# A change to a kernel

A Trainium2 kernel in Tile for eight cores. Each change is traced through the code before it is run; then its result is given, and at the end why.

## The inputs

From the reference program:

~~~python
D_MODEL = 2048
BATCH = 1
SEQ = 512
DEPTH = 1
CTX_LEN = 256
GRID_W = 64
ROPE_BASE = 10000.0
EPS = 1e-6
NEG = -1e30
BLOCK = 128
MLA_HEADS = 8
MLA_NOPE = 128
MLA_ROPE = 64
MLA_V = 128
MLA_Q_RANK = 512
MLA_KV_RANK = 512
MLA_WIDTH = MLA_HEADS * MLA_V
SWA_HEADS = 16
SWA_KV_HEADS = 4
SWA_GROUP = SWA_HEADS // SWA_KV_HEADS
SWA_HEAD_DIM = 64
SWA_WIDTH = SWA_HEADS * SWA_HEAD_DIM
SWA_KV_WIDTH = SWA_KV_HEADS * SWA_HEAD_DIM
WINDOW = 128
IN_SPLITS = (MLA_Q_RANK, MLA_KV_RANK, MLA_ROPE, MLA_WIDTH,
             SWA_WIDTH, SWA_KV_WIDTH, SWA_KV_WIDTH, SWA_WIDTH,
             D_MODEL, D_MODEL)
IN_WIDTH = 512 + 512 + 64 + 1024 + 1024 + 256 + 256 + 1024 + 2 * D_MODEL
kernel_name = "hybrid_mla_swa_sink_gated_dit_block"
_drawn_inputs = setup_float32
def setup_float32(seed: int = 0) -> dict:
    key = jax.random.key(0)
    ks = jax.random.split(key, 20)
    D = D_MODEL
    def nrm(k, shape, fan_in):
        return jax.random.normal(k, shape, jnp.float32) * (fan_in ** -0.5)
    return {
        "x": jax.random.normal(ks[0], (BATCH, SEQ, D), jnp.float32),
        "c": jax.random.normal(ks[1], (BATCH, D), jnp.float32),
        "ctx": jax.random.normal(ks[2], (BATCH, CTX_LEN, D), jnp.float32),
        "c_ctx": jax.random.normal(ks[3], (D,), jnp.float32),
        "w_ada": nrm(ks[4], (DEPTH, D, 3 * D), D),
        "b_ada": 0.02 * jax.random.normal(ks[5], (DEPTH, 3 * D), jnp.float32),
        "norm_g": 1.0 + 0.02 * jax.random.normal(ks[6], (DEPTH, D), jnp.float32),
        "w_in": nrm(ks[7], (DEPTH, D, IN_WIDTH), D),
        "b_in": 0.02 * jax.random.normal(ks[8], (DEPTH, IN_WIDTH), jnp.float32),
        "q_norm_g": 1.0 + 0.02 * jax.random.normal(ks[9], (DEPTH, MLA_Q_RANK), jnp.float32),
        "kv_norm_g": 1.0 + 0.02 * jax.random.normal(ks[10], (DEPTH, MLA_KV_RANK), jnp.float32),
        "w_uq": nrm(ks[11], (DEPTH, MLA_Q_RANK, MLA_HEADS * (MLA_NOPE + MLA_ROPE)), MLA_Q_RANK),
        "w_ukv": nrm(ks[12], (DEPTH, MLA_KV_RANK, MLA_HEADS * (MLA_NOPE + MLA_V)), MLA_KV_RANK),
        "sink": jax.random.normal(ks[13], (DEPTH, SWA_HEADS), jnp.float32),
        "w_branch_a": nrm(ks[14], (DEPTH, MLA_WIDTH, D), MLA_WIDTH),
        "w_branch_b": nrm(ks[15], (DEPTH, SWA_WIDTH, D), SWA_WIDTH),
        "w_out": nrm(ks[16], (DEPTH, D, D), D),
        "final_g": 1.0 + 0.02 * jax.random.normal(ks[17], (D,), jnp.float32),
    }
def setup_float32(seed=0):
    import zlib
    import numpy as np
    out = dict(_drawn_inputs(seed))
    spreads = {}
    factors = {'b_ada': 5.177,
     'norm_g': 8.0,
     'b_in': 7.587,
     'q_norm_g': 8.0,
     'kv_norm_g': 8.0,
     'sink': 8.0,
     'final_g': 2.826}
    for name, (base, spread) in spreads.items():
        noise = np.random.default_rng([zlib.crc32(name.encode()), seed]).standard_normal(out[name].shape)
        drawn = base * np.exp(spread * noise) if base else spread * noise
        out[name] = __import__('jax').numpy.asarray(drawn.astype(out[name].dtype))
    for name, factor in factors.items():
        out[name] = (out[name] * factor).astype(out[name].dtype)
    return out
def setup_inputs():
    return {k: jnp.asarray(v).astype(jnp.bfloat16) for k, v in setup_float32(0).items()}
~~~

## The kernel

This version passes the check below.

~~~python
import numpy as np
import ml_dtypes
from concourse import mybir, bass
ALL = ("core_a", "core_b", "hbm")
G = [list(range(8))]
bf = mybir.dt.bfloat16
hf = mybir.dt.float16
f32 = mybir.dt.float32
AF = mybir.ActivationFunctionType
OP = mybir.AluOpType
AX = mybir.AxisListType
EPS = 1e-6
NP, KV = 2048, 512
def input_shard_spec():
    return {
        "x": (None, None, ALL),
        "ctx": (None, None, ALL),
        "norm_g": (None, ALL),
        "w_uq": (None, None, ALL),
        "w_ukv": (None, None, ALL),
        "sink": (None, ALL),
        "w_branch_a": (None, None, ALL),
        "w_branch_b": (None, None, ALL),
        "w_out": (None, None, ALL),
        "final_g": (ALL,),
    }
def _tables():
    n = np.arange(16, dtype=np.float32)
    inv = (10000.0 ** (-n / 16)).astype(np.float32)
    s = np.arange(512)
    pos = [(s // 64).astype(np.float32), (s % 64).astype(np.float32)]
    cos = np.zeros((128, 512), np.float32)
    sin = np.zeros((128, 512), np.float32)
    perm = np.zeros((128, 128), np.float32)
    for d in range(128):
        e = d % 64
        ang = pos[e // 32] * inv[e % 16]
        cos[d], sin[d] = np.cos(ang), np.sin(ang)
        if e % 32 < 16:
            perm[d + 16, d] = -1.0
        else:
            perm[d - 16, d] = 1.0
    q = np.arange(128)[:, None]
    k = np.arange(128)[None, :]
    mprev = np.where(k >= q, 0.0, -1e30)
    mnext = np.where(k <= q, 0.0, -1e30)
    cb = np.concatenate([np.eye(128), perm, mprev, mnext], axis=1).astype(ml_dtypes.bfloat16)
    return np.concatenate([cos, sin], axis=1).astype(np.float16), cb
def kernel(tc, ins, outs):
    nc = tc.nc
    out = outs[0]
    cs_np, cb_np = _tables()
    cs_d = nc.inline_tensor(cs_np, name="cs_tab")
    cb_d = nc.inline_tensor(cb_np, name="cb_tab")
    pid = nc.sync.partition_id()
    pida = nc.scalar.partition_id()
    pidv = nc.vector.partition_id()
    w_in, b_in, w_ada, b_ada = ins["w_in"], ins["b_in"], ins["w_ada"], ins["b_ada"]
    V, S, T, P = nc.vector, nc.scalar, nc.tensor, nc.gpsimd
    with (
        tc.sbuf_pool(name="sb", bufs=1) as sb,
        tc.sbuf_pool(name="wk", bufs=2) as wk,
        tc.psum_pool(name="pa", bufs=3) as pa,
        tc.psum_pool(name="ps", bufs=2) as psS,
        tc.psum_pool(name="pt", bufs=1) as pt,
        tc.manual_schedule(),
    ):
        xs = sb.tile([128, 6, 256], bf, name="xs")
        CT = sb.tile([32, 128], bf, name="CT")
        VA = sb.tile([8, 128], bf, name="VA")
        VT = sb.tile([16, 128], bf, name="VT")
        cb = sb.tile([128, 512], bf, name="cb")
        wad = [sb.tile([128, 16, 256], bf, tag="wad%d" % i, name="wad%d" % i) for i in range(3)]
        bB = sb.tile([128, 72], bf, name="bB")
        def ld_ada(s, k0, k1):
            nc.sync.dma_start(
                out=wad[s][:, k0:k1, :],
                in_=w_ada[0, k0 * 128:k1 * 128, bass.ds(pid * 256 + s * 2048, 256)].rearrange("(k p) c -> p k c", p=128))
        def ld_win(t, off, n):
            nc.sync.dma_start(out=t, in_=w_in[0, :, bass.ds(pid * n + off, n)].rearrange("(k p) c -> p k c", p=128))
        def vcol(row, src, n):
            nc.scalar.dma_start(out=VT[row - 8:row - 8 + n, :], in_=src)
        ones = sb.tile([128, 128], bf, name="ones")
        mhalf = sb.tile([128, 12], f32, name="mhalf")
        V.memset(mhalf[:], -0.5)
        V.memset(ones[:], 1.0)
        warm = sb.tile([1, 4], f32, name="warm")
        nc.sync.dma_start(out=xs[:, 0:4, :], in_=ins["x"][0].rearrange("(t p) c -> p t c", p=128))
        nc.sync.dma_start(out=xs[:, 4:6, :], in_=ins["ctx"][0].rearrange("(t p) c -> p t c", p=128))
        nc.scalar.dma_start(out=cb[:], in_=cb_d[:])
        nc.scalar.dma_start(out=CT[0:16, :], in_=ins["c"][0].rearrange("(k p) -> k p", p=128))
        nc.scalar.dma_start(out=CT[16:32, :], in_=ins["c_ctx"][:].rearrange("(k p) -> k p", p=128))
        S.activation(warm[:], mhalf[0:1, 0:4], AF.Tanh)
        ld_ada(1, 0, 8)
        ld_ada(0, 0, 8)
        nc.sync.dma_start(out=VA[0:2, :], in_=ins["norm_g"][0].rearrange("(k p) -> k p", p=128))
        nc.sync.dma_start(
            out=VA[2:8, :], in_=b_ada[0].rearrange("(s c) -> s c", s=3)[:, bass.ds(pid * 256, 256)].rearrange("s (k p) -> s k p", p=128))
        identb, perm, mprev, mnext = (cb[:, i * 128:(i + 1) * 128] for i in range(4))
        idh = sb.tile([128, 128], hf, name="idh")
        ident = idh[:]
        wA = sb.tile([128, 16, 128], bf, name="wA")
        wB = sb.tile([128, 16, 72], bf, name="wB")
        wQ = sb.tile([128, 16, 128], bf, name="wQ", tag="wq0")
        wGA = sb.tile([128, 16, 128], bf, name="wGA", tag="wq1")
        wGB = sb.tile([128, 16, 128], bf, name="wGB")
        wMA = sb.tile([128, 16, 256], bf, name="wMA")
        wMB = sb.tile([128, 16, 256], bf, name="wMB")
        cst = sb.tile([128, 1024], hf, name="cst")
        cosT, sinT = cst[:, 0:512], cst[:, 512:1024]
        wuq = sb.tile([128, 4, 256], bf, name="wuq")
        wukv = sb.tile([128, 4, 256], bf, name="wukv")
        fgb = sb.tile([128, 256], bf, name="fgb")
        skb = sb.tile([128, 2], bf, name="skb")
        bgr = sb.tile([1, 256], bf, name="bgr")
        ssx = sb.tile([128, 6], f32, name="ssx")
        SX = sb.tile([128, 8, 6], f32, name="SX")
        hT = sb.tile([128, 6, 2, 128], hf, name="hT")
        H = sb.tile([128, 6, 8, 2, 128], hf, name="H")
        cg = sb.tile([128, 768], hf, name="cg")
        CGM = sb.tile([128, 8192], hf, name="CGM")
        CG1 = CGM[:, 0:4096].rearrange("p (r c) -> p r c", r=8)
        CG2 = CGM[:, 4096:6144].rearrange("p (r c) -> p r c", r=8)
        cs = sb.tile([128, 6], f32, name="cs")
        CS = sb.tile([128, 2, 8, 4], f32, name="CS")
        bkp = sb.tile([128, 6, 8], hf, name="bkp")
        BKP = sb.tile([128, 8, 6, 8], hf, name="BKP")
        bkv = sb.tile([128, 6, 64], hf, name="bkv")
        BKV = sb.tile([128, 8, 6, 64], hf, name="BKV")
        hb = sb.tile([128, 512], bf, name="hb")
        HB = sb.tile([128, 8, 512], bf, name="HB")
        ha = sb.tile([128, 512], bf, name="ha")
        HA = sb.tile([128, 8, 512], bf, name="HA")
        mg = sb.tile([128, 4, 2, 128], bf, name="mg")
        MG = CGM[:].bitcast(bf).rearrange("p (h r i c) -> p h r i c", h=4, r=8, i=2)
        ygf = sb.tile([128, 4, 129], f32, name="yg")
        yg = ygf[:].bitcast(bf)
        ys = ygf[:, :, 128:129]
        YGf = H[:].rearrange("p t r i c -> p (t r i c)").bitcast(f32)[:, 0:4 * 8 * 129].rearrange("p (t r c) -> p t r c", t=4, r=8)
        YG = H[:].rearrange("p t r i c -> p (t r i c)").bitcast(bf)[:, 0:4 * 8 * 258].rearrange("p (t r c) -> p t r c", t=4, r=8)
        YS = YGf[:, :, :, 128:129].rearrange("p t r o -> p t (r o)")
        shared = [SX, H, CGM, CS, BKP, BKV, HB, HA]
        with tc.collective(replica_groups=G, shared_outs=[t[:] for t in shared], sems=20) as cc:
            sem_i = iter(cc.sems)
            def bcast(pairs, pats):
                sem = next(sem_i)
                inc = 0
                for (dst, src), pat in zip(pairs, pats):
                    inc += cc.remote_dma_broadcast_einops(dst, src, remote_sem=sem, repeat=pat, exact_deps=False)
                cc.wait_inc(sem, inc, acquire=[d for d, _ in pairs])
            def after_here(*tiles):
                for t in tiles:
                    P.memset(t, 0.0)
            for t in range(6):
                j = wk.tile([128, 256], bf, tag="junk%d" % (t % 2), bufs=1)
                if t % 2 == 1:
                    S.activation(j[:], xs[:, t, :], AF.Square, accum_out=ssx[:, t:t + 1])
                else:
                    V.scalar_tensor_tensor(j[:], xs[:, t, :], 1.0, xs[:, t, :], OP.mult, OP.mult, accum_out=ssx[:, t:t + 1])
            bcast([(SX[:], ssx[:])], ["R p c -> S p R c"])
            after_here(wad[1][0:1, 8, 0:1])
            for k0, k1 in ((8, 14), (14, 16)):
                ld_ada(1, k0, k1)
                ld_ada(0, k0, k1)
            ld_win(wA[:], 0, 128)
            th = sb.tile([32, 128], f32, name="th")
            sc = sb.tile([32, 128], f32, name="sc")
            scb = sb.tile([32, 128], hf, name="scb")
            S.activation(th[:], CT[:], AF.Tanh, scale=0.5)
            vcol(16, ins["q_norm_g"][0].rearrange("(k p) -> k p", p=128), 4)
            vcol(20, ins["kv_norm_g"][0].rearrange("(k p) -> k p", p=128), 4)
            vcol(8, b_in[0, bass.ds(pida * 128, 128)].rearrange("(k p) -> k p", p=128), 1)
            vcol(9, b_in[0, 1088:3136].rearrange("(s c) -> s c", s=2)[:, bass.ds(pida * 128, 128)], 2)
            vcol(11, b_in[0, bass.ds(pida * 128 + 3648, 128)].rearrange("(k p) -> k p", p=128), 1)
            vcol(12, b_in[0, 4672:8768].rearrange("(s c) -> s c", s=2)[:, bass.ds(pida * 256, 256)].rearrange("s (k p) -> s k p", p=128), 4)
            V.tensor_copy(idh[:], identb)
            V.scalar_tensor_tensor(sc[:], th[:], 1.0, CT[:], OP.add, OP.mult)
            V.tensor_scalar(scb[:], sc[:], 0.5, None, OP.mult)
            tp = pt.tile([128, 1024], hf, tag="tr")
            tpb = tp[:, 64:128].bitcast(bf)
            T.transpose(tp[:, 0:32], scb[:], ident[0:32, 0:32])
            sT = sb.tile([128, 2, 16], hf, name="sT")
            V.tensor_copy(sT[:], tp[:, 0:32].rearrange("p (a k) -> p a k", a=2))
            xT = [psS.tile([128, 1024], f32, tag="S", name="xT%d" % i) for i in range(2)]
            ad = [pa.tile([128, 512], f32, tag="acc", name="ad%d" % i) for i in range(3)]
            ad.append(pt.tile([128, 512], f32, tag="tr", name="ad3"))
            va = sb.tile([128, 8], f32, name="va")
            vt0 = sb.tile([128, 2], f32, name="vt0")
            tva = xT[0][:, 768:896].bitcast(bf)
            def ada(k0, k1):
                for k in range(k0, k1):
                    for s in range(2):
                        for i in range(2):
                            T.matmul(ad[2 * s + i][:, 0:2], lhsT=wad[s][:, k, i * 128:(i + 1) * 128], rhs=sT[:, :, k], start=(k == 0), stop=(k == 15))
            ada(0, 8)
            def warm_up(n):
                for _ in range(n):
                    T.matmul(xT[1][:, 768:1024], lhsT=identb, rhs=cb[:, 0:256], start=True, stop=True)
            warm_up(4)
            sxs = sb.tile([128, 6], f32, name="sxs")
            V.tensor_reduce(sxs[:], SX[:].rearrange("p r c -> p c r"), AX.X, OP.add)
            V.tensor_scalar(sxs[:], sxs[:], 1.0 / NP, EPS, OP.mult, OP.add)
            rsx = sb.tile([128, 6], f32, name="rsx")
            P.tensor_tensor(rsx[:], sxs[:], mhalf[:, 0:6], OP.pow)
            dg = sb.tile([128, 6, 128], hf, name="dg", tag="xn")
            for t in range(6):
                V.tensor_scalar(dg[:, t, :], ident, rsx[:, t:t + 1], None, OP.mult)
                for i in range(2):
                    T.matmul(xT[i][:, t * 128:(t + 1) * 128], lhsT=xs[:, t, i * 128:(i + 1) * 128], rhs=dg[:, t, :], start=True, stop=True)
            T.transpose(tva[:, 0:8], VA[:], identb[0:8, 0:8])
            V.tensor_copy(va[:], tva[:, 0:8])
            V.tensor_scalar(vt0[:], va[:, 4:6], 1.0, None, OP.add)
            warm_up(4)
            ada(8, 16)
            Gs = sb.tile([128, 2, 2], f32, name="Gs")
            Sh = sb.tile([128, 2, 2], f32, name="Sh")
            for i in range(2):
                V.tensor_scalar(Gs[:, i, :], ad[2 + i][:, 0:2], vt0[:, i:i + 1], va[:, i:i + 1], OP.add, OP.mult)
                S.activation(Sh[:, i, :], ad[i][:, 0:2], AF.Identity, bias=va[:, 2 + i:3 + i])
            for t0, t1 in ((0, 1), (1, 2), (2, 3), (3, 4), (4, 6)):
                a = 0 if t0 < 4 else 1
                if t0 == 4:
                    after_here(wMA[0:1, 0, 0:1], wB[0:1, 0, 0:1])
                    ld_win(wMA[:], 4672, 256)
                    ld_win(wB[:, :, 0:64], 3136, 64)
                    ld_win(wB[:, :, 64:72], 1024, 8)
                    nc.sync.dma_start(out=bB[:, 0:64], in_=b_in[0:1, bass.ds(pid * 64 + 3136, 64)].to_broadcast([128, 64]))
                    nc.sync.dma_start(out=bB[:, 64:72], in_=b_in[0:1, bass.ds(pid * 8 + 1024, 8)].to_broadcast([128, 8]))
                for i in range(2):
                    src = xT[i][:, t0 * 128:t1 * 128].rearrange("p (t c) -> p t c", c=128)
                    if i == 0:
                        V.tensor_scalar(hT[:, t0:t1, i, :], src, Gs[:, i, a:a + 1], Sh[:, i, a:a + 1], OP.mult, OP.add)
                    else:
                        S.activation(hT[:, t0:t1, i, :], src, AF.Identity, scale=Gs[:, i, a:a + 1], bias=Sh[:, i, a:a + 1])
                bcast([(H[:, t], hT[:, t]) for t in range(t0, t1)], ["R p i c -> S p R i c"] * (t1 - t0))
            tv = pt.tile([128, 1024], bf, tag="tr", name="tv")
            vt = sb.tile([128, 24], f32, name="vt")
            gown = sb.tile([128, 1], f32, name="gown")
            hm = sb.tile([128, 8], f32, name="hm")
            T.transpose(tv[:, 0:16], VT[:], identb[0:16, 0:16])
            wps = pa.tile([128, 512], f32, tag="acc", name="wps")
            for _ in range(7):
                T.matmul(wps[:], lhsT=identb, rhs=cb[:], start=True, stop=True)
            V.tensor_copy(vt[:, 8:24], tv[:, 0:16])
            V.tensor_copy(gown[:], vt[:, bass.ds(pidv + 16, 1)])
            V.tensor_scalar(hm[:], vt[:, 8:16], 0.5, None, OP.mult)
            sq = sb.tile([128, 768], bf, name="sq")
            def lat_mm(t0, t1, ps):
                for k in range(16):
                    T.matmul(ps, lhsT=wA[:, k, :], rhs=H[:, t0:t1, k // 2, k % 2, :], start=(k == 0), stop=(k == 15))
                sl = slice(t0 * 128, t1 * 128)
                V.tensor_scalar(cg[:, sl], ps, vt[:, 8:9], gown[:], OP.add, OP.mult)
                S.activation(sq[:, sl], ps, AF.Square, bias=vt[:, 8:9])
            def lat_send(c0, c1):
                pss = pt.tile([128, 512], f32, tag="tr", name="pss")
                for t in range(c0, c1):
                    T.matmul(pss[:, t:t + 1], lhsT=sq[:, t * 128:(t + 1) * 128], rhs=ones[:, 0:1], start=True, stop=True)
                V.tensor_copy(cs[:, c0:c1], pss[:, c0:c1])
                gdst, h = (CG1, 0) if c0 == 0 else (CG2, 1)
                bcast([(gdst, cg[:, c0 * 128:c1 * 128]), (CS[:, h, :, 0:c1 - c0], cs[:, c0:c1])], ["R p c -> S p R c"] * 2)
            tm = sb.tile([128, 4, 512], bf, name="tm")
            def mgate(j, w, c0):
                ps = pa.tile([128, 512], f32, tag="acc", name="mg%d" % j)
                for k in range(16):
                    T.matmul(ps[:], lhsT=w[:, k, c0:c0 + 128], rhs=H[:, 0:4, k // 2, k % 2, :], start=(k == 0), stop=(k == 15))
                    if k == 3:
                        yield
                S.activation(tm[:, j, :], ps[:], AF.Tanh, bias=hm[:, 4 + j:5 + j], scale=0.5)
                yield
            def kv_mm(t0, t1):
                for t in range(t0, t1):
                    o = psb[:, t * 72:(t + 1) * 72]
                    for k in range(16):
                        T.matmul(o, lhsT=H[:, t, k // 2, k % 2, :], rhs=wB[:, k, :], start=(k == 0), stop=(k == 15))
            for t in range(4):
                pl = (pa if t < 2 else psS).tile([128, 512], f32, tag="acc" if t < 2 else "S", name="pl%d" % t)
                lat_mm(t, t + 1, pl[:, 0:128])
            m0 = mgate(0, wMA, 0)
            next(m0)
            lat_send(0, 4)
            P.memset(wuq[:, :, 192:256], 0.0)
            after_here(wuq[0:1, 0, 0:1], wukv[0:1, 0, 0:1], cst[0:1, 0:1])
            nc.sync.dma_start(out=wuq[:, :, 0:192], in_=ins["w_uq"][0].rearrange("(k p) c -> p k c", p=128))
            nc.sync.dma_start(out=wukv[:], in_=ins["w_ukv"][0].rearrange("(k p) c -> p k c", p=128))
            nc.sync.dma_start(out=cst[:], in_=cs_d[:])
            nc.scalar.dma_start(out=skb[:], in_=ins["sink"][0:1, :].to_broadcast([128, 2]))
            next(m0)
            psb = pa.tile([128, 512], f32, tag="acc", name="psb")
            kv_mm(0, 4)
            pl = psS.tile([128, 512], f32, tag="S", name="pl4")
            lat_mm(4, 6, pl[:, 0:256])
            kv_mm(4, 6)
            m1 = mgate(1, wMA, 128)
            next(m1)
            bb = bB[:].unsqueeze(1).to_broadcast([128, 6, 72])
            pb6 = psb[:, 0:432].rearrange("p (t c) -> p t c", t=6)
            V.tensor_tensor(bkp[:], pb6[:, :, 64:72], bb[:, :, 64:72], OP.add)
            lat_send(4, 6)
            bcast([(BKP[:], bkp[:])], ["R p t c -> S p R t c"])
            V.tensor_tensor(bkv[:], pb6[:, :, 0:64], bb[:, :, 0:64], OP.add)
            bcast([(BKV[:], bkv[:])], ["R p t c -> S p R t c"])
            next(m1)
            wbr = sb.tile([128, 16, 256], bf, tag="wad0", name="wbr")
            wbb, wba = wbr[:, 0:8, :], wbr[:, 8:16, :]
            wo = sb.tile([128, 16, 256], bf, tag="wad1", name="wo")
            after_here(wGA[0:1, 0, 0:1])
            ld_win(wGA[:], 1088, 128)
            ld_win(wQ[:], 2112, 128)
            ld_win(wGB[:], 3648, 128)
            ld_ada(2, 0, 16)
            nc.sync.dma_start(out=bgr[:], in_=b_ada[0:1, bass.ds(pid * 256 + 4096, 256)])
            nc.sync.dma_start(out=wo[:], in_=ins["w_out"][0].rearrange("(k p) c -> p k c", p=128))
            ld_win(wMB[:], 6720, 256)
            nc.sync.dma_start(out=wba, in_=ins["w_branch_a"][0].rearrange("(k p) c -> p k c", p=128))
            nc.sync.dma_start(out=wbb, in_=ins["w_branch_b"][0].rearrange("(k p) c -> p k c", p=128))
            nc.sync.dma_start(out=fgb[:], in_=ins["final_g"][:].unsqueeze(0).to_broadcast([128, 256]))
            ga = sb.tile([128, 512], bf, name="ga")
            gb = sb.tile([128, 512], bf, name="gb")
            qraw = sb.tile([128, 512], hf, name="qraw")
            gbc = sb.tile([128, 256], hf, name="gbc")
            def ev_gate(g, col):
                def ev(ps):
                    t = wk.tile([128, 512], bf, tag="gt", name="gt")
                    z = wk.tile([128, 512], bf, tag="gz", name="gz")
                    S.activation(t[:], ps[:], AF.Tanh, bias=hm[:, col - 8:col - 7], scale=0.5)
                    S.activation(z[:], ps[:], AF.Identity, bias=hm[:, col - 8:col - 7], scale=0.5)
                    V.scalar_tensor_tensor(g[:], t[:], 1.0, z[:], OP.add, OP.mult)
                return ev
            def ev_q(ps):
                S.activation(qraw[:], ps[:], AF.Identity, bias=vt[:, 10:11])
            def ev_m(j):
                def ev(ps):
                    S.activation(tm[:, j, :], ps[:], AF.Tanh, bias=hm[:, 4 + j:5 + j], scale=0.5)
                return ev
            def ev_gbc(ps):
                V.tensor_scalar(gbc[:], ps[:, 0:256], 0.5, None, OP.mult)
            def filler():
                for name, w, c0, ev in (("ga", wGA, 0, ev_gate(ga, 9)), ("q", wQ, 0, ev_q), ("gb", wGB, 0, ev_gate(gb, 11)),
                                        ("gbc", wad[2], 0, ev_gbc),
                                        ("mb0", wMB, 0, ev_m(2)), ("mb1", wMB, 128, ev_m(3))):
                    ps = pa.tile([128, 512], f32, tag="acc", name="f" + name)
                    for k in range(16):
                        if name == "gbc":
                            T.matmul(ps[:, 0:256], lhsT=sT[:, 0, k:k + 1].to_broadcast([128, 128]), rhs=w[:, k, :], start=(k == 0), stop=False)
                        else:
                            T.matmul(ps[:], lhsT=w[:, k, c0:c0 + 128], rhs=H[:, 0:4, k // 2, k % 2, :], start=(k == 0), stop=(k == 15))
                        if k < 15:
                            yield None
                    if name == "gbc":
                        T.matmul(ps[:, 0:256], lhsT=ones[0:1, :], rhs=bgr[:], start=False, stop=True)
                    ev(ps)
                    yield name
            fgen = filler()
            done = set()
            def fill(n):
                for _ in range(n):
                    r = next(fgen, "end")
                    if r:
                        done.add(r)
            def fill_until(name):
                while name not in done and "end" not in done:
                    fill(1)
            def rope(dsts, raw):
                ps = pa.tile([128, 512], f32, tag="acc", name="rps")
                T.matmul(ps[:], lhsT=perm, rhs=raw, start=True, stop=True)
                t1 = wk.tile([128, 512], hf, tag="rope1", name="t1")
                t2 = wk.tile([128, 512], hf, tag="rope2", name="t2")
                V.tensor_tensor(t1[:], raw, cosT, OP.mult)
                V.tensor_tensor(t2[:], ps[:], sinT, OP.mult)
                for dst, a, b in dsts:
                    V.tensor_tensor(dst, t1[a:b, :], t2[a:b, :], OP.add)
            css = sb.tile([128, 2, 6], f32, name="css")
            rc = sb.tile([128, 2, 6], f32, name="rc")
            for h, (c0, c1) in enumerate(((0, 4), (4, 6))):
                V.tensor_reduce(css[:, :, c0:c1], CS[:, h, :, 0:c1 - c0].rearrange("p (a r) c -> p a c r", a=2), AX.X, OP.add)
                V.tensor_scalar(css[:, :, c0:c1], css[:, :, c0:c1], 1.0 / KV, EPS, OP.mult, OP.add)
                P.tensor_tensor(rc[:, :, c0:c1], css[:, :, c0:c1], mhalf[:, 0:2 * (c1 - c0)].rearrange("p (a c) -> p a c", a=2), OP.pow)
            qsc = sb.tile([128, 4], f32, name="qsc")
            nqsc = sb.tile([128, 4], f32, name="nqsc")
            qn = sb.tile([128, 512], hf, name="qn")
            qrraw = sb.tile([128, 512], hf, name="qrraw")
            qr = sb.tile([128, 512], hf, name="qr")
            kv = sb.tile([128, 6, 256], hf, name="kv", tag="xn")
            kT = sb.tile([128, 768], hf, name="kT")
            kp = sb.tile([128, 6, 128], hf, name="kp")
            kpraw = sb.tile([128, 512], hf, name="kpraw")
            kpT = sb.tile([128, 768], hf, name="kpT")
            def mla_kv(t0, t1):
                ps = psS.tile([128, 512], f32, tag="S", name="kvp")
                for t in range(t0, t1):
                    o = ps[:, (t - t0) * 256:(t - t0 + 1) * 256]
                    src = CG1[:, :, t * 128:(t + 1) * 128] if t < 4 else CG2[:, :, (t - 4) * 128:(t - 3) * 128]
                    for k in range(4):
                        T.matmul(o, lhsT=src[:, 4 + k, :], rhs=wukv[:, k, :], start=(k == 0), stop=(k == 3))
                for t in range(t0, t1):
                    o = ps[:, (t - t0) * 256:(t - t0 + 1) * 256]
                    if t % 2:
                        V.tensor_scalar(kv[:, t, :], o, rc[:, 1, t:t + 1], None, OP.mult)
                    else:
                        S.activation(kv[:, t, :], o, AF.Copy, scale=rc[:, 1, t:t + 1])
            psq = pa.tile([128, 512], f32, tag="acc")
            for k in range(4):
                T.matmul(psq[:], lhsT=wuq[:, k, 128:256], rhs=CG1[:, k, :], start=(k == 0), stop=(k == 3))
            S.copy(qrraw[:], psq[:])
            P.memset(kp[:, :, 64:128], 0.0)
            V.tensor_copy(kp[:, :, 0:64].rearrange("p t (r c) -> p t r c", r=8), BKP[:].rearrange("p r t c -> p t r c"))
            psn = pa.tile([128, 512], f32, tag="acc")
            for k in range(4):
                T.matmul(psn[:], lhsT=wuq[:, k, 0:128], rhs=CG1[:, k, :], start=(k == 0), stop=(k == 3))
            V.tensor_copy(qn[:], psn[:])
            tp = pt.tile([128, 1024], hf, tag="tr")
            for t in range(6):
                T.transpose(tp[:, t * 128:(t + 1) * 128], kp[:, t, :], ident)
            S.copy(kpraw[:], tp[:, 0:512])
            S.copy(kpT[:, 512:768], tp[:, 512:768])
            rope([(qr[:], 0, 128)], qrraw[:])
            mla_kv(0, 2)
            rope([(kpT[:, 0:512], 0, 128)], kpraw[:])
            V.tensor_scalar(qsc[:], rc[:, 0, 0:4], 192.0 ** -0.5, None, OP.mult)
            V.tensor_scalar(nqsc[:], qsc[:], -1.0, None, OP.mult)
            mla_kv(2, 4)
            mla_kv(4, 6)
            tp = pt.tile([128, 1024], hf, tag="tr")
            fill(2)
            for t in range(6):
                T.transpose(tp[:, t * 128:(t + 1) * 128], kv[:, t, 0:128], ident)
            V.tensor_copy(kT[:, 0:384], tp[:, 0:384])
            S.copy(kT[:, 384:768], tp[:, 384:768])
            fill(4)
            def flip(p, n):
                tp = pt.tile([128, 1024], hf, tag="tr", name="tp")
                for j in range(n // 128):
                    T.transpose(tp[:, j * 128:(j + 1) * 128], p[:, j * 128:(j + 1) * 128], ident)
                pT = wk.tile([128, 768], hf, tag="pT", bufs=3, name="pT")
                c = n // 2
                V.tensor_copy(pT[:, 0:c], tp[:, 0:c])
                S.copy(pT[:, c:n], tp[:, c:n])
                return pT
            po = pa.tile([128, 512], f32, tag="acc", name="mlo")
            Oa = sb.tile([128, 512], hf, name="Oa")
            def mla_scores(b):
                Sp = psS.tile([128, 1024], f32, tag="S", name="Sp")
                bs = slice(b * 128, (b + 1) * 128)
                for c0, c1 in ((0, 512), (512, 768)):
                    T.matmul(Sp[:, c0:c1], lhsT=qn[:, bs], rhs=kT[:, c0:c1], start=True, stop=False)
                    T.matmul(Sp[:, c0:c1], lhsT=qr[:, bs], rhs=kpT[:, c0:c1], start=False, stop=True)
                st = wk.tile([128, 8], f32, tag="st", bufs=6, name="st")
                V.tensor_reduce(st[:, 0:1], Sp[:, 0:768], AX.X, OP.max)
                V.tensor_scalar(st[:, 2:3], st[:, 0:1], nqsc[:, b:b + 1], None, OP.mult)
                p = wk.tile([128, 768], hf, tag="p", bufs=3, name="p")
                S.activation(p[:], Sp[:, 0:768], AF.Exp, bias=st[:, 2:3], scale=qsc[:, b:b + 1], accum_out=st[:, 3:4])
                return p, st
            def mla_values(b, pT, st):
                bs = slice(b * 128, (b + 1) * 128)
                for t in range(6):
                    T.matmul(po[:, bs], lhsT=pT[:, t * 128:(t + 1) * 128], rhs=kv[:, t, 128:256], start=(t == 0), stop=(t == 5))
                V.reciprocal(st[:, 6:7], st[:, 3:4])
                V.tensor_scalar(Oa[:, bs], po[:, bs], st[:, 6:7], None, OP.mult)
            def heads_out(O, g, dst):
                tp = pt.tile([128, 1024], hf, tag="tr", name="to")
                for b in range(4):
                    T.transpose(tp[:, b * 128:(b + 1) * 128], O[:, b * 128:(b + 1) * 128], ident)
                V.tensor_tensor(dst, tp[:, 0:512], g[:], OP.mult)
            sc_, fl_ = {}, {}
            for b in range(7):
                if b < 4:
                    sc_[b] = mla_scores(b)
                fill(6)
                if 0 <= b - 2 < 4:
                    fl_[b - 2] = flip(sc_[b - 2][0], 768)
                if 0 <= b - 3 < 4:
                    fill(2)
                    mla_values(b - 3, fl_[b - 3], sc_[b - 3][1])
            fill_until("q")
            grp = pidv // 2
            kk = sb.tile([128, 6, 128], hf, name="kk")
            vS = sb.tile([128, 6, 64], hf, name="vS")
            V.tensor_copy(kk[:, :, 0:64], BKV[:, bass.ds(grp, 1), :, :].squeeze(1))
            V.tensor_copy(kk[:, :, 64:128], kk[:, :, 0:64])
            V.tensor_copy(vS[:], BKV[:, bass.ds(grp + 4, 1), :, :].squeeze(1))
            qs = sb.tile([128, 2, 512], hf, name="qs")
            P.memset(qs[64:128, 0, :], 0.0)
            P.memset(qs[0:64, 1, :], 0.0)
            rope([(qs[0:64, 0, :], 0, 64), (qs[64:128, 1, :], 64, 128)], qraw[:])
            tp = pt.tile([128, 1024], hf, tag="tr")
            for t in range(6):
                T.transpose(tp[:, t * 128:(t + 1) * 128], kk[:, t, :], ident)
            kraw = sb.tile([128, 512], hf, name="kraw")
            ksT = sb.tile([128, 768], hf, name="ksT")
            S.copy(kraw[:], tp[:, 0:512])
            S.copy(ksT[:, 512:768], tp[:, 512:768])
            fill(4)
            heads_out(Oa, ga, ha[:])
            bcast([(HA[:], ha[:])], ["R p c -> S p R c"])
            rope([(ksT[:, 0:512], 0, 128)], kraw[:])
            fill(6)
            skf = sb.tile([128, 2], f32, name="skf")
            V.tensor_copy(skf[:], skb[:])
            pw = pa.tile([128, 512], f32, tag="acc", name="swo")
            Ob = sb.tile([128, 512], hf, name="Ob")
            def swa_scores(b, h):
                tiles = [t for t in (b - 1, b, b + 1) if 0 <= t < 4]
                nw = len(tiles) * 128
                n = nw + 256
                Sp = psS.tile([128, 1024], f32, tag="S", name="Sw")
                q_ = qs[:, h, b * 128:(b + 1) * 128]
                T.matmul(Sp[:, 0:nw], lhsT=q_, rhs=ksT[:, tiles[0] * 128:tiles[0] * 128 + nw], start=True, stop=False)
                for mt, m in ((b - 1, mprev), (b + 1, mnext)):
                    if mt in tiles:
                        o = (mt - tiles[0]) * 128
                        last = mt == b + 1 or b == 3
                        T.matmul(Sp[:, o:o + 128], lhsT=identb, rhs=m, start=False, stop=last)
                if nw == 256:
                    T.matmul(Sp[:, 256:512], lhsT=q_, rhs=ksT[:, 512:768], start=True, stop=True)
                else:
                    T.matmul(Sp[:, 384:512], lhsT=q_, rhs=ksT[:, 512:640], start=True, stop=True)
                    T.matmul(Sp[:, 512:640], lhsT=q_, rhs=ksT[:, 640:768], start=True, stop=True)
                st = wk.tile([128, 8], f32, tag="st", bufs=6, name="st")
                V.tensor_reduce(st[:, 0:1], Sp[:, 0:n], AX.X, OP.max)
                V.tensor_scalar(st[:, 1:2], st[:, 0:1], 0.125, skf[:, h:h + 1], OP.mult, OP.max)
                V.tensor_scalar(st[:, 2:3], st[:, 1:2], -1.0, None, OP.mult)
                p = wk.tile([128, 768], hf, tag="p", bufs=3, name="pw")
                S.activation(p[:, 0:n], Sp[:, 0:n], AF.Exp, bias=st[:, 2:3], scale=0.125, accum_out=st[:, 3:4])
                S.activation(st[:, 4:5], skf[:, h:h + 1], AF.Exp, bias=st[:, 2:3])
                return p, n, tiles + [4, 5], st
            def swa_values(b, h, pT, vt_, st):
                o = pw[:, b * 128 + h * 64:b * 128 + (h + 1) * 64]
                for j, t in enumerate(vt_):
                    T.matmul(o, lhsT=pT[:, j * 128:(j + 1) * 128], rhs=vS[:, t, :], start=(j == 0), stop=(j == len(vt_) - 1))
                V.tensor_scalar(st[:, 5:6], st[:, 3:4], st[:, 4:5], None, OP.add)
                V.reciprocal(st[:, 6:7], st[:, 5:6])
                S.activation(Ob[:, b * 128 + h * 64:b * 128 + (h + 1) * 64], o, AF.Copy, scale=st[:, 6:7])
            fill_until("gbc")
            for k in range(0, 16, 4):
                P.tensor_tensor(wo[:, k:k + 4, :], wo[:, k:k + 4, :], gbc[:].unsqueeze(1).to_broadcast([128, 4, 256]), OP.mult)
            units = [(b, h) for b in range(4) for h in range(2)]
            sc_, fl_ = {}, {}
            for u in range(len(units) + 3):
                if u < len(units):
                    sc_[u] = swa_scores(*units[u])
                fill(3)
                if 0 <= u - 2 < len(units):
                    fl_[u - 2] = flip(sc_[u - 2][0], sc_[u - 2][1])
                if 0 <= u - 3 < len(units):
                    swa_values(*units[u - 3], fl_[u - 3], sc_[u - 3][2], sc_[u - 3][3])
            fill_until("gbc")
            heads_out(Ob, gb, hb[:])
            bcast([(HB[:], hb[:])], ["R p c -> S p R c"])
            fill_until("mb1")
            u_ = sb.tile([128, 2, 512], f32, name="u_")
            for ct in range(2):
                pA = pa.tile([128, 512], f32, tag="acc", name="pA")
                for k in range(8):
                    T.matmul(pA[:], lhsT=wba[:, k, ct * 128:(ct + 1) * 128], rhs=HA[:, k, :], start=(k == 0), stop=(k == 7))
                V.scalar_tensor_tensor(u_[:, ct, :], tm[:, ct, :], 1.0, pA[:], OP.add, OP.mult)
            for qd in range(4):
                qs_ = slice(qd * 128, (qd + 1) * 128)
                pB = pa.tile([128, 512], f32, tag="acc", name="pB")
                for ct in range(2):
                    for k in range(8):
                        T.matmul(pB[:, ct * 128:(ct + 1) * 128], lhsT=wbb[:, k, ct * 128:(ct + 1) * 128], rhs=HB[:, k, qs_],
                                 start=(k == 0), stop=(k == 7))
                w_ = wk.tile([128, 2, 128], f32, tag="mw", name="mw")
                V.scalar_tensor_tensor(w_[:], tm[:, 2:4, qs_], 1.0, pB[:, 0:256].rearrange("p (i c) -> p i c", i=2), OP.add, OP.mult)
                V.tensor_tensor(mg[:, qd], w_[:], u_[:, :, qs_], OP.add)
                bcast([(MG[:, qd], mg[:, qd])], ["R p i c -> S p R i c"])
            fill_until("end")
            epst = sb.tile([128, 1], f32, name="epst")
            V.memset(epst[:], EPS)
            S.activation(warm[:], mhalf[0:1, 0:4], AF.Sqrt, bias=epst[0:1, :], scale=-1.0)
            def finish(rt):
                f = wk.tile([128, 4], f32, tag="fs", name="f")
                V.tensor_reduce(f[:, 0:1], YS[:, rt], AX.X, OP.add)
                S.activation(f[:, 1:2], f[:, 0:1], AF.Sqrt, bias=epst[:], scale=1.0 / NP)
                V.reciprocal(f[:, 2:3], f[:, 1:2])
                o = sb.tile([128, 8, 256], bf, tag="wq%d" % (rt % 2), name="o%d" % rt)
                V.tensor_scalar(o[:, 0:6, :], YG[:, rt, 0:6, 0:256], f[:, 2:3], None, OP.mult)
                S.activation(o[:, 6:8, :], YG[:, rt, 6:8, 0:256], AF.Copy, scale=f[:, 2:3])
                with tc.If(pid == 0):
                    nc.sync.dma_start(out=out[0, rt * 128:(rt + 1) * 128, :], in_=o[:].rearrange("p r c -> p (r c)"))
            for rt in range(4):
                pO = pa.tile([128, 512], f32, tag="acc", name="pO")
                T.matmul(pO[:, 0:256], lhsT=identb, rhs=xs[:, rt, :], start=True, stop=False)
                for k in range(16):
                    T.matmul(pO[:, 0:256], lhsT=MG[:, rt, k // 2, k % 2, :], rhs=wo[:, k, :], start=False, stop=(k == 15))
                j = wk.tile([128, 256], bf, tag="junk1", bufs=1, name="j")
                S.activation(j[:], pO[:, 0:256], AF.Square, accum_out=ys[:, rt])
                V.tensor_tensor(yg[:, rt, 0:256], pO[:, 0:256], fgb[:], OP.mult)
                bcast([(YGf[:, rt], ygf[:, rt, :])], ["R p c -> S p R c"])
                if rt >= 1:
                    finish(rt - 1)
            finish(3)
~~~

## The check

Each version is built for the chip and then run in the instruction-level simulator with its race detector on. The run must end, and the outputs must be finite and agree with the reference within bounds. A version can fail by a data race, a semaphore race, a deadlock, NaN or inf, wrong values, a read of memory that it has not written, or a refusal by the build. The simulator fills memory that was never written with NaN and refuses most reads of bytes that still belong to an earlier tile. Tile gives a tile its slot at its first write; tiles of one tag take their slots in the order in which the code first writes them, while other ready work may be reordered; a deadlock over slots is found when the kernel is built.

## Change 1, to the kernel above

~~~diff
--- before.py
+++ after.py
@@ -1,6 +1,8 @@
 import numpy as np
 import ml_dtypes
 from concourse import mybir, bass
+from concourse.libnrt import PhysicalAddress
+from concourse.replica_groups import get_dma_mask_from_physical, logical_to_physical_core_id
 ALL = ("core_a", "core_b", "hbm")
 G = [list(range(8))]
 bf = mybir.dt.bfloat16
@@ -553,6 +555,7 @@
                 for k in range(8):
                     T.matmul(pA[:], lhsT=wba[:, k, ct * 128:(ct + 1) * 128], rhs=HA[:, k, :], start=(k == 0), stop=(k == 7))
                 V.scalar_tensor_tensor(u_[:, ct, :], tm[:, ct, :], 1.0, pA[:], OP.add, OP.mult)
+            V.memset(YS, 1.0)
             for qd in range(4):
                 qs_ = slice(qd * 128, (qd + 1) * 128)
                 pB = pa.tile([128, 512], f32, tag="acc", name="pB")
@@ -568,6 +571,23 @@
             epst = sb.tile([128, 1], f32, name="epst")
             V.memset(epst[:], EPS)
             S.activation(warm[:], mhalf[0:1, 0:4], AF.Sqrt, bias=epst[0:1, :], scale=-1.0)
+            def to_root(rt):
+                sem = next(sem_i)
+                for arm in tc.SwitchCoreId([mybir.EngineType.Pool]):
+                    rank = arm.logical % 8
+                    phys = [logical_to_physical_core_id(arm.logical - rank + r, arm.node_id_4) for r in range(8)]
+                    pas = [PhysicalAddress.from_phys(p) for p in phys]
+                    mask = 0xFFFF
+                    for p in phys:
+                        mask &= get_dma_mask_from_physical(arm.pa.phys, p)
+                    assert mask.bit_count() == 8
+                    cc.remote_dma_fused([bass.RemoteDMATransfer(
+                        dma_engine_mask=mask,
+                        srcs=[ygf[:, rt, :]],
+                        dsts=[bass.Dst(YGf[:, rt, rank, :], rid=pas[0].rid, pnc=pas[0].pnc, write_sem=sem.sem)],
+                        tell=[bass.Dst(None, rid=pa_.rid, pnc=pa_.pnc, write_sem=sem.sem) for pa_ in pas[1:]],
+                    )])
+                cc.wait_inc(sem, 64, acquire=[YGf[:, rt]])
             def finish(rt):
                 f = wk.tile([128, 4], f32, tag="fs", name="f")
                 V.tensor_reduce(f[:, 0:1], YS[:, rt], AX.X, OP.add)
@@ -586,7 +606,7 @@
                 j = wk.tile([128, 256], bf, tag="junk1", bufs=1, name="j")
                 S.activation(j[:], pO[:, 0:256], AF.Square, accum_out=ys[:, rt])
                 V.tensor_tensor(yg[:, rt, 0:256], pO[:, 0:256], fgb[:], OP.mult)
-                bcast([(YGf[:, rt], ygf[:, rt, :])], ["R p c -> S p R c"])
+                to_root(rt)
                 if rt >= 1:
                     finish(rt - 1)
             finish(3)
~~~

### Trace

1. Hunks in order.
   - Imports: `PhysicalAddress`, `get_dma_mask_from_physical` and `logical_to_physical_core_id`. No memory is touched.
   - `V.memset(YS, 1.0)`, placed between the `u_` loop and the `qd` loop. It writes 4 x 8 fp32 words per partition inside `H`, on VectorE.
   - `to_root(rt)`: one semaphore from `sem_i`, a switch over core ids on Pool, a fused remote DMA from `ygf[:, rt, :]` into `YGf[:, rt, rank, :]` on rank 0, tells to ranks 1 to 7, and a wait for 64.
   - The call `to_root(rt)` replaces the last `bcast`.

2. Semaphore supply. `sems=20`. The users are `SX` 1, `H` 5 (pairs of t: 0, 1, 2, 3, 4-5), `lat_send` 2, `BKP` 1, `BKV` 1, `HA` 1, `HB` 1 and `MG` 4, which make 16. Four `to_root` calls reach 20. Each `next(sem_i)` sits outside the arm loop, so all arms of one call share one semaphore, and none is shared between two values of rt. The supply is exact.

3. Does the count of 64 agree with the increments? `assert mask.bit_count() == 8` fixes eight engines per sender. Rank 0 is named in `dsts` with `write_sem=sem.sem`; ranks 1 to 7 are named in `tell=[... for pa_ in pas[1:]]` with the same semaphore. Every receiver is therefore named exactly once by each of eight senders, itself included. If each engine posts +1 to each named receiver, a receiver collects 8 x 8 = 64, which matches `cc.wait_inc(sem, 64, ...)`. On the DMA side, the Trainium skill says each participating engine's last descriptor is a strongly ordered +1 that lands after that engine's data. How the fused builder counts is not printed. A lower total would hang and a higher one would let the wait be met early; the assertion of 8 fits the 8 x 8 reading.

4. Can the wait be met before all data is at rank 0? The threshold is the full total from all senders, so under the +1 reading no partial set reaches 64. An engine's semaphore write follows its own data. On ranks 1 to 7 the signal carries no data to them, and nothing writes their `YGf` remotely, so no order is needed there.

5. Shapes and addresses. `ygf[:, rt, :]` is [128, 129] fp32. `YGf[:, rt, rank, :]` is [128, 129] fp32, at word (rt*8 + rank)*129. For rt=0, rank 0 this is word 0; for rt=1, rank 3 it is 11*129 = 1419; for rt=3, rank 7 it is 31*129 = 3999, ending at 4128. That is 16512 bytes of the 24576 in `H`. The eight senders write disjoint slots, and the column order stays rank order as in the old `"R p c -> S p R c"`.
   Rank comes from `arm.logical % 8` and the base from `arm.logical - rank`. The store happens under `pid == 0`. With `G = [list(range(8))]`, rank 0 is the core with `pid` 0, provided the logical id follows the partition id; the lines that define this are not printed.

6. Is the source complete? `ys[:, rt]` comes from the Square with `accum_out`, and `yg[:, rt, 0:256]` fills 512 bytes, that is words 0 to 127; word 128 is `ys`. All 129 words are written before the send in code order. The reader is a Pool-queue DMA of SBUF, with no PSUM operand, and Tile tracks the tile `ygf`.

7. The memset: is its operand legal? `YS` is fp32 at word 128 of each 129-word slot, so byte offset 512 + 516n, a multiple of 4. It is SBUF, written by VectorE with dims [128, 4, 8]. The value 1.0 is an ordinary fp32 immediate. This is legal.

8. Does the memset destroy live data in `H`? The words lie in tiles t = 0 to 4 of `H` (up to byte 16512 of 6 x 4096). Readers of `H` are `lat_mm`, `kv_mm`, `mgate` and the filler's `ga`, `q`, `gb`, `mb0` and `mb1`. `fill_until("mb1")` precedes the memset in code, and `mb1` is the last filler entry. Every matmul reading `H` on this core is thus earlier in program order, and Tile makes the cross-engine WAR wait. No later code reads the old `H` for the right answer.

9. Can a remote write to rank 0's `YGf` meet rank 0's memset, or be overwritten by it? The memset stands on VectorE before `V.tensor_tensor(mg[:, qd], ...)` for qd=0. The Trainium skill describes the VectorE queue as strict FIFO and says the next operation does not start until the pipe empties, barring an unheld neighbour.
   Between the memset and the send of `mg[:, 0]` stand `V.scalar_tensor_tensor(w_...)` and the `tensor_tensor`, the latter depending on the former through a Tile wait on VectorE's semaphore. That wait on a later VectorE tick covers the earlier memset. `mg` for qd=0 then goes out by `bcast`.

10. Following that chain to the sender at rt=0: `T.matmul(... lhsT=MG[:, rt, ...])` needs the wait on `MG[:, 0]`, which needs rank 0's part; then Square and the product write `ygf`; then Pool sends. Every sender's write therefore happens after rank 0's memset. For rt=1 and rt=3 the same holds through `MG[:, 1]` and `MG[:, 3]`, whose sends are later still.
    Rank 0's TensorE reads of `H` are covered too: `tm[:, 3]` comes from `mb1`, and `mg` reads `tm[:, 2:4]`, so PE has passed all reads of `H` before any `mg` leaves. That closes the cross-core hazard without relying on a hidden handshake.

11. What do ranks 1 to 7 compute in `finish`? `YS[:, rt]` is now 1.0 in eight words, so the sum is 8, the Sqrt argument is 8/2048 + 1e-6, and the reciprocal is about 16.
    `YG[:, rt, r, 0:256]` on those cores still holds fp16 hidden values reinterpreted as bf16. These bytes were written by the `H` broadcasts, and the tile is the same, so this is neither unwritten memory nor another tile's.
    Could they be NaN? A bf16 NaN or inf needs bits 14 to 7 all ones, at least 0x7F80. A finite fp16 is at most 0x7BFF, so the value is finite, about 2.7e36 at most, and times 16 stays below the 3.4e38 limit. Without the memset, the fp32 word could have been negative or huge; the memset closes that. These results stay in `o`, because the store is inside `tc.If(pid == 0)`.

12. On rank 0, `finish(rt)` reads `YS[:, rt]` and `YG[:, rt]`. `cc.wait_inc(..., acquire=[YGf[:, rt]])` names exactly those bytes, all 8 x 129 words, and precedes `finish(rt-1)` in code. The memset's 1.0 is fully overwritten by the eight sums of squares. Values equal those of the broadcast.

13. Deadlock. All eight cores run one arm of each switch, four times, on Pool. The waits follow the sends in code order, so core r's send for rt does not depend on its own wait for rt. Rank 0's result depends on senders that depend on `MG` and, through the `finish` calls ahead of them in code, on arrivals of earlier rt. No new pool tag or slot appears, and no DMA transpose is in the kernel to meet the remote writes. The builder's treatment of switch arms is not printed.

14. Weighing. No fault was followed to a failure. The riskiest access is the remote write to `YGf[:, rt, rank, :]` on rank 0 against its memset and old reads of `H`; `V.tensor_tensor(mg[:, qd], w_[:], u_[:, :, qs_], OP.add)`, with its broadcast, closes it. What remains open is the fused call's increments and the mask assertion. The forecast is that the version passes.

Verdict before the run: it passes the check (chance of passing: 75 in 100).

### Result

The version passed the check.

## Why change 1 passed

A near version failed with a data race:

~~~text
concourse.bass_interp.WorkerRaceCondition: Worker process crashed during simulation: 1 (exit code 1)
Worker 1 raised bass_rust.RaceCondition: Multi-core race on H_158: prior op issued by core 0, current op issued by core 6 (detected on core 0)
WRITE(H_158) without proper synchronization with prior op WRITE(H_158) which is core 0 DVE instruction #151, but this WRITE is only synchronized with core 0 DVE instructions through #144.
Prior Instruction I-1368 : DVE Memset wait:S[collective_1_88]>=16 out=[dt.float32@H_158_set+128:[[6144, 128], [129, 32]]] mode=Const constant=1065353216  layer=timed_kernel
[cut]
~~~

From that version to this one:

~~~diff
--- before.py
+++ after.py
@@ -556,4 +556,5 @@
                     T.matmul(pA[:], lhsT=wba[:, k, ct * 128:(ct + 1) * 128], rhs=HA[:, k, :], start=(k == 0), stop=(k == 7))
                 V.scalar_tensor_tensor(u_[:, ct, :], tm[:, ct, :], 1.0, pA[:], OP.add, OP.mult)
+            V.memset(YS, 1.0)
             for qd in range(4):
                 qs_ = slice(qd * 128, (qd + 1) * 128)
@@ -568,5 +569,4 @@
                 bcast([(MG[:, qd], mg[:, qd])], ["R p i c -> S p R i c"])
             fill_until("end")
-            V.memset(YS, 1.0)
             epst = sb.tile([128, 1], f32, name="epst")
             V.memset(epst[:], EPS)
~~~

The delicate point is that rank 0's `YGf` aliases `H`. Other cores write it remotely, and nothing in `to_root` tells them that rank 0's own `V.memset(YS, 1.0)` is finished. As called here, `cc.wait_inc` executes nothing and holds no engine. It delays this core's later accesses to the `acquire` buffers, so it cannot order a local write made before the remote ones.

The order has to come from a message that leaves rank 0 after the memset. Here the memset precedes the `qd` loop, so `V.tensor_tensor(mg[:, qd], w_[:], u_[:, :, qs_], OP.add)` follows it on VectorE. The `MG` broadcast carries that order to every sender, whose `ygf` is computed from `MG[:, rt]`.

The near version put the memset after the loop. Its message names core 0's DVE Memset #151 and a core 6 write synchronized only through #144. After the first `mg` add, three trips of two VectorE operations and then the memset make seven instructions, so #144 is likely the `qd = 0` add and the write likely that of `rt = 0`. The rule comes from the code; the message confirms it.

The trace in hindsight. The forecast was right. Steps 9 and 10 decide it: the memset precedes the first `mg` add, and each sender's write depends on that broadcast. The recount holds: 16 earlier semaphores plus 4 make 20, 8 x 8 is 64, 31 x 129 is 3999 with an end at 4128 words, and 0x7BFF read as bf16, nearer 2.65e36 than the trace's 2.7e36, stays finite when multiplied by 16. Step 3 rested on a conditional about how the fused send increments, step 5 on the unprinted link from `arm.logical` to `pid`, and step 13 on the builder's treatment of arms. The pass settles all three for the simulator; no chip run is shown.

To carry over. When a broadcast becomes a send to one core, check that every local write to the receiving buffer precedes, on the receiver, a message on which each sender's write depends. A declared wait on the receiver orders its later accesses, not its earlier ones.
